# A change to a kernel

A Trainium2 kernel in raw Bass. Each change is traced through the code before it is run; then its result is given, and at the end why.

## The inputs

From the reference program:

~~~python
D_MODEL = 1024
BATCH = 1
SEQ = 256
DEPTH = 1
MEM_LEN = 256
MEM_HEADS = 4
MEM_HEAD_DIM = D_MODEL // MEM_HEADS
A_HEADS = 8
A_HEAD_DIM = 64
A_WIDTH = A_HEADS * A_HEAD_DIM
MOBA_BLOCK = 256
MOBA_TOPK = 3
B_HEADS = 4
B_QK_DIM = 64
B_V_DIM = 2 * B_QK_DIM
B_QK_WIDTH = B_HEADS * 2 * B_QK_DIM
B_WIDTH = B_HEADS * B_V_DIM
MIX_WIDTH = A_WIDTH + B_WIDTH
IN_WIDTH = 3 * A_WIDTH + 2 * B_QK_WIDTH + B_WIDTH
IN_SPLITS = [A_WIDTH, 2 * A_WIDTH, 3 * A_WIDTH, 3 * A_WIDTH + B_QK_WIDTH, 3 * A_WIDTH + 2 * B_QK_WIDTH]
N_ATT_HEADS = A_HEADS + B_HEADS
REL_BUCKETS = 32
REL_MAX_DIST = 128
D_FF = -(-8 * D_MODEL // (3 * 256)) * 256
Q_BLOCK = 128
EPS = 1e-6
NEG_INF = -1e30
DEPTH_2 = 2
HEAD_DIM = 64
ATTN_Q_HEADS = 8
ATTN_KV_HEADS = 2
ATTN_GROUP = ATTN_Q_HEADS // ATTN_KV_HEADS
WINDOW = 128
ATTN_BLOCK = 128
ROPE_THETA = 10000.0
ATTN_WIDTH = ATTN_Q_HEADS * HEAD_DIM
KV_WIDTH = ATTN_KV_HEADS * HEAD_DIM
CONV_WIDTH = D_MODEL // 2
SHORT_CONV_K = 3
GLA_HEADS = 4
def setup_inputs(seed=0):
    out = dict(first_inputs(seed))
    for name, value in second_inputs(seed + 1).items():
        if name != "x":
            out[name + "_2"] = value
    return out
def setup_inputs(seed=0):
    import zlib
    import numpy as np
    out = dict(_drawn_inputs(seed))
    spreads = {}
    factors = {'moba_out_g': 3.037,
     'diff_subln_g': 3.437,
     'cross_norm_g': 8.0,
     'mem_norm_g': 8.0,
     'ffn_norm_g': 3.022,
     'ffn_conv_b_2': 3.083,
     'ple_norm_2': 5.677,
     'hy_q_norm_2': 8.0,
     'hy_k_norm_2': 8.0,
     'gla_gate_bias_2': 2.961,
     'gla_o_norm_2': 3.019,
     'hy_sinks_2': 6.493}
    for name, (base, spread) in spreads.items():
        noise = np.random.default_rng([zlib.crc32(name.encode()), seed]).standard_normal(out[name].shape)
        drawn = base * np.exp(spread * noise) if base else spread * noise
        out[name] = __import__('jax').numpy.asarray(drawn.astype(out[name].dtype))
    for name, factor in factors.items():
        out[name] = (out[name] * factor).astype(out[name].dtype)
    return out
~~~

## The kernel

This version passes the check below. Parts that the changes do not touch are left out, as marked.

~~~python
from contextlib import ExitStack
import math
import numpy as np
import concourse.bass as bass
from concourse import mybir
F32 = mybir.dt.float32
F32R = mybir.dt.float32r
I32 = mybir.dt.int32
U8 = mybir.dt.uint8
ALU = mybir.AluOpType
ACT = mybir.ActivationFunctionType
AX_X = mybir.AxisListType.X
P = 128
T = 256
TT = T // P
DM = 1024
KT = DM // P
FF = 2816
FT = FF // P
U = 3
# ... lines 21 to 33 left out
PAIRS = FT // 2
LAG = 2
# ... lines 36 to 57 left out
FIRST, COUNT, FIRST_OUT = {}, {}, {}
_c = _o = 0
for _name, _k, _outputs in PHASES:
    FIRST[_name], COUNT[_name], FIRST_OUT[_name] = _c, _k, _o
# ... lines 62 to 83 left out
class Counts:
    def __init__(self, engine):
        self.engine, self.taken, self.sent = engine, {}, {}
        self.per_turn = {}
    def next(self, sem, events=1):
        self.taken[sem] = self.taken.get(sem, 0) + events
        return self.taken[sem]
    def one(self, sem):
        self.sent[sem] = self.sent.get(sem, 0) + 1
        return 1
# ... lines 94 to 122 left out
def program(nc, io, out):
    with ExitStack() as stack:
        place = {"at": (nc.sbuf_base + 31) // 32 * 32}
        def at(name, offset, shape, dtype=F32):
            return nc.alloc_sbuf_tensor_at(name, [P] + shape, dtype, offset=offset)
# ... lines 128 to 133 left out
        W_AT = place["at"]
# ... lines 135 to 141 left out
        def tiles_at(name, offset, tiles):
            first = offset % 32 // 4
            room = at(name, offset // 32 * 32, [tiles * T + 8], F32R)
            return room[:, first:first + tiles * T].rearrange("p (k t) -> p k t", t=T)
        def parts_at(name, offset):
            first = offset % 32 // 4
# ... lines 148 to 199 left out
        H = place["at"]
        H_SIZE = 52 * 1024 + 256
        TR = H + H_SIZE
        TR_SIZE = 17 * 1024 + 512
        assert TR + TR_SIZE <= nc.sbuf_usable_end, (TR + TR_SIZE, nc.sbuf_usable_end)
        KB = 1024
        MOVED = (DISTANCE - (H - W_AT)) % 256
        qkv = at("qkv", H, [20, T])
        v_tok = at("v_tok", H + 24 * KB, [TT, DM])
# ... lines 209 to 211 left out
        mem_v = (at("mem_v_hi", H + 16 * KB, [TT, DM], F32R), at("mem_v_lo", H + 24 * KB, [TT, DM], F32R))
        probs_m = tuple(tiles_at(name, start + DISTANCE, KT).rearrange("p (h a) t -> p h (a t)", a=2)
                        for name, start in (("probs_m_hi", H + 44 * KB), ("probs_m_lo", TR)))
        att_b = at("att_b", H + 12 * KB, [TT, 4 * P])
        bias_tab = at("bias_tab", TR, [ATT_HEADS, 2 * P])
        mem_k = tuple(tiles_at(name, TR + DISTANCE + offset * KB, KT) for name, offset in (("mem_k_hi", 8), ("mem_k_lo", 0)))
        still = at("still", TR + 12 * KB, [T])
# ... lines 219 to 230 left out
        gated_z = at("gated_z", TR, [2, U, T])
        gate_z, up_z = gated_z[:, 0, :, :], gated_z[:, 1, :, :]
        gate_act = at("gate_act", TR + 6 * KB, [U, T])
        hid = at("hid", TR + 9 * KB, [U, T])
        CONV_T = 2 + T
        conv_in = at("conv_in", TR, [2, 2, CONV_T])
        conv_out = at("conv_out", TR + 4128, [2, 2, T])
        conv_gelu = at("conv_gelu", TR + 4128 + 4 * KB, [2, T])
        conv_hid = at("conv_hid", TR + 4128 + 6 * KB, [2, T])
        conv_tap = at("conv_tap", B_AT, [2, 2, T])
        p_hi, p_lo = (tiles_at(name, H + MOVED + offset * KB, 2) for name, offset in (("p_hi", 46), ("p_lo", 48)))
        p_in = at("p_in", H + 50 * KB + 256, [2, T])
# ... lines 243 to 248 stand in the diff
        hy_cos = at("hy_cos", H + 19 * KB, [5, T])
        hy_kmean = at("hy_kmean", H + 24 * KB, [T])
        hy_krough = at("hy_krough", H + 25 * KB, [T])
        hy_knewton = at("hy_knewton", TR + 4128, [T])
# ... lines 253 to 257 left out
        hy_conv_in = at("hy_conv_in", TR, [4, CONV_T])
        hy_conv = at("hy_conv", TR + 4128, [4, T])
        hy_att = at("hy_att", TR + 4128 + 4 * KB, [4, T])
        hy_sink = at("hy_sink", TR + 4128 + 8 * KB, [2, 8])
        hy_qscale = at("hy_qscale", TR + 4128 + 8 * KB + 64, [2, 8])
        hy_qmean, hy_qrough, hy_qnewton = (at(name, TR + 4128 + 8 * KB + 128 + 64 * i, [TT * 8]) for i, name in enumerate(
            ("hy_qmean", "hy_qrough", "hy_qnewton")))
        rstd_mem_sq = at("rstd_mem_sq", TR + 12 * KB + 512, [T])
        rope_i = at("rope_i", TR + 14 * KB, [T], I32)
        hy_eps = at("hy_eps", TR + 15 * KB, [T])
        rope_a = at("rope_a", TR + 15 * KB, [T])
        rope_n = at("rope_n", TR + 16 * KB, [T])
        rope_r = at("rope_r", TR + 12 * KB, [2, T])
        gla = at("gla", H, [24, T])
        gla_v = at("gla_v", H + 24 * KB, [TT, DM])
# ... lines 273 to 276 left out
        gla_w = [at("gla_w0", H + 46 * KB, [4, T]), at("gla_w1", TR + 8 * KB, [4, T])]
        gla_lr = at("gla_lr", H + 50 * KB, [T])
        gla_o = at("gla_o", TR, [8, T])
        gla_z = at("gla_z", TR + 12 * KB, [4, T])
        gla_wlr = at("gla_wlr", TR + 16 * KB, [KT, 16])
        gla_q = at("gla_q", TR, [4, TT, 3 * P // 2])
        gla_up = at("gla_up", COS_AT, [512])
        gla_ot = at("gla_ot", TR + 8 * KB, [TT, DM])
        o_square, o_rstd = row_sum[:, 0, :], row_rec[:, 1, :]
        o_mean, o_rough, o_newton = row_max[:, 0, :], neg_max[:, 0, :], row_rec[:, 0, :]
        gla_wlr_both = at("gla_wlr_both", TR + 16 * KB + 512, [KT, LR_ROWS], F32R)
# ... lines 288 to 290 left out
        G = [g_banks[:, i, :] for i in range(U)]
        D = [d_banks[:, i, :] for i in range(4)] + [g_banks[:, U, :]]
# ... lines 293 to 295 left out
        def sem(name):
            return stack.enter_context(nc.semaphore(name))
        loaded = [sem(f"loaded{i}") for i in range(U)]
        hi_done, lo_done = sem("hi_done"), sem("lo_done")
        piece_loaded = [sem(f"piece_loaded{i}") for i in range(4)]
        piece_hi, piece_lo, got_table = sem("piece_hi"), sem("piece_lo"), sem("got_table")
        chunk_done, evicted = sem("chunk_done"), sem("evicted")
        full_dve, full_act = sem("full_dve"), sem("full_act")
        att_full, att_drained = sem("att_full"), sem("att_drained")
        drained_dve, drained_act = sem("drained_dve"), sem("drained_act")
        x_ready, x_gated = sem("x_ready"), sem("x_gated")
        x_hi_done, x_split = sem("x_hi_done"), sem("x_split")
        sq_done, sq_total, sq_for_pe, att_squared = sem("sq_done"), sem("sq_total"), sem("sq_for_pe"), sem("att_squared")
        mean_done, rough_done = sem("mean_done"), sem("rough_done")
        max_done, exp_done, probs_done = sem("max_done"), sem("exp_done"), sem("probs_done")
        mixed_ready = sem("mixed_ready")
        bank_hi = sem("bank_hi")
        lam_dots_done, lam_exp_done = sem("lam_dots_done"), sem("lam_exp_done")
        act_done, tap_done, conv_done = sem("act_done"), sem("tap_done"), sem("conv_done")
        hid_done, hid_hi_done, hid_split = sem("hid_done"), sem("hid_hi_done"), sem("hid_split")
        p_hi_done, p_split = sem("p_hi_done"), sem("p_split")
        angles_done, rope_done, qk_gained, qk_rotated, sink_done = (
            sem(s) for s in ("angles_done", "rope_done", "qk_gained", "qk_rotated", "sink_done"))
        bias_row = sem("bias_row")
        scales_ready, heads_squared = sem("scales_ready"), sem("heads_squared")
        level_read = sem("level_read")
        hy_half_lo = sem("hy_half_lo")
        lr_full, lr_hi_done, lr_split, o_squared = sem("lr_full"), sem("lr_hi_done"), sem("lr_split"), sem("o_squared")
        lr_ready, logit_done, soft_done, decay_done, expo_done, level_ready, gla_scores_done, silu_done = (
            sem(s) for s in ("lr_ready", "logit_done", "soft_done", "decay_done", "expo_done", "level_ready",
                             "gla_scores_done", "silu_done"))
        got_x = [sem(f"got_x{i}") for i in range(KT // 2)]
        got_const, got_par, got_conv, got_mem, got_bias, got_small, got_rope, got_p, got_gla, got_swap, got_kswap = (sem(s) for s in (
            "got_const", "got_par", "got_conv", "got_mem", "got_bias", "got_small", "got_rope", "got_p", "got_gla", "got_swap", "got_kswap"))
        still_ready, ones_ready = sem("still_ready"), sem("ones_ready")
        half_done, half_evicted = sem("half_done"), sem("half_evicted")
# ... lines 332 to 337 stand in the diff
                return name[:, i:i + 1]
            c = PCOL[name] + i
            return par[:, c:c + 1]
        def weights_of(part, c, slot, cols=slice(0, CHUNK)):
            at_col = start_col(c)
            return part[:, slot, at_col + cols.start:at_col + cols.stop]
# ... lines 344 to 385 left out
        def _(sp):
            count = Counts(sp)
            def load(c, slot):
                if reused(c):
                    sp.wait_ge(lo_done, c - (U - 1))
                sp.dma_start(raw[:, slot, :], io["weights"][bass.ds(c, 1)].rearrange("o p c -> p (o c)")).then_inc(loaded[slot], 16)
            def swap_quarters(tiles):
                for i in range(4):
                    there, here = i * 32, (i ^ 1) * 32
                    sp.dma_start(hy_swap[there:there + 32, tiles, :], hy_qk[here:here + 32, tiles, :]).then_inc(got_swap, 16)
            def stream(first, last):
                count.each(last - first, lambda i, im: load(i + first, (im + first) % U))
            sp.dma_start(par[:, 0:N_PARAM], io["par"][:, 0:N_PARAM]).then_inc(got_par, 16)
            for i in range(PIECES[0]):
                landed = loaded[0] if i == PIECES[0] - 1 else piece_loaded[i]
                sp.dma_start(raw[:, 0, piece(0, i)], io["weights"][0][:, piece(0, i)]).then_inc(landed, 16)
            sp.dma_start(onehot[0:N_BUCKETS + 1, :], io["onehot"]).then_inc(got_table, 16)
            sp.dma_start(table[0:N_BUCKETS, :], io["rel_bias_table"]).then_inc(got_table, 16)
            for i in range(PIECES[1]):
                landed = loaded[1] if i == PIECES[1] - 1 else piece_loaded[PIECES[0] - 1 + i]
                sp.dma_start(raw[:, 1, piece(1, i)], io["weights"][1][:, piece(1, i)]).then_inc(landed, 16)
            load(2, 2)
            sp.dma_start(const[:], io["const"]).then_inc(got_const, 16)
            lambdas = io["diff_lambda"].rearrange("l a b -> (l a b)").partition_broadcast(P)
            sp.dma_start(lam_in[:].rearrange("p a b -> p (a b)"), lambdas).then_inc(got_small, 16)
            sp.dma_start(sinks[:], io["hy_sinks_2"].rearrange("l h -> (l h)").partition_broadcast(P)).then_inc(got_small, 16)
            for c in range(3, 5):
                load(c, c % U)
            sp.dma_start(mem_t[:], io["mem_t"]).then_inc(got_mem, 16)
            sp.wait_ge(drained_act, 1)
            copies = bias_rows[0:ATT_HEADS, :].unsqueeze(1).broadcast_to([ATT_HEADS, SKEW, N_DIST])
            sp.dma_start(bias_dram.rearrange("s (h c) -> h s c", h=ATT_HEADS), copies).then_inc(bias_stored, 16)
            load(5, 5 % U)
            load(6, 6 % U)
            sp.wait_ge(bias_stored, 16)
            width = ATT_HEADS * N_DIST
            step = P // SKEW
            for r in (0, 4, 1, 5, 2, 6, 3, 7):
                skewed = bass.AP(bias_dram.tensor, P - 1 - r, [[width - step, SKEW], [N_DIST, ATT_HEADS], [1, 2 * P]])
                sp.dma_start(bias_tab[r:P:step], skewed).then_inc(got_bias, 16)
            stream(7, FIRST["up0"] + U)
            sp.dma_start(par[:, CONV_COL:N_PCOLS], io["par"][:, CONV_COL:N_PCOLS]).then_inc(got_conv, 16)
            sp.dma_start(rope_i[:], io["positions_2"].rearrange("b s -> (b s)").partition_broadcast(P)).then_inc(got_rope, 16)
            stream(FIRST["up0"] + U, FIRST["hy_in"] + 7)
            sp.wait_ge(evicted, FIRST_OUT["hy_in"] + 2)
            swap_quarters(slice(0, 4))
            sp.wait_ge(qk_gained, 1)
# ... lines 433 to 435 left out
            sp.wait_ge(qk_rotated, 1)
            for i in range(2):
                sp.dma_start(hy_kswap[(1 - i) * 64:(2 - i) * 64, :], hy_qk[i * 64:(i + 1) * 64, 4, :]).then_inc(got_kswap, 16)
            stream(FIRST["hy_in"] + 9, FIRST["ffn1"] + FT)
            sp.dma_start(p_in[:], io["p_t"][0]).then_inc(got_p, 16)
            stream(FIRST["ffn1"] + FT, FIRST["gla_in"])
            sp.dma_start(gla_wlr[:], io["gla_w_lr"]).then_inc(got_gla, 16)
            sp.dma_start(gla_up[0:UP_ROWS, :], io["gla_up"]).then_inc(got_gla, 16)
# ... lines 444 to 449 stand in the diff
            for i, (part, tokens) in enumerate(parts):
                sp.wait_ge(x_gated, GATED + i + 1)
                sp.dma_start(out[:, part, tokens], x[:, part, tokens]).then_inc(out_stored, 16)
            sp.wait_ge(out_stored, 16 * (len(parts) + 1))
        @block.tensor
        def _(pe):
# ... lines 456 to 458 left out
            def acquire(b):
                if b in free_at:
                    pe.wait_ge(*free_at[b])
# ... lines 462 to 467 left out
            def mm(out, lhsT, rhs, start=True, stop=True):
                return pe.matmul(out, lhsT, rhs, start=start, stop=stop, skip_group_check=True)
            def turn(out, src, n=P):
                return pe.transpose(out, src, ident[0:n, 0:n])
            def chunk(name, j, jm, moving, fresh=False, between=None, at_k=None, order=range(KT), in_d=None, half=None):
                c, n = j + FIRST[name], j + FIRST_OUT[name]
                slot, bank = (FIRST[name] + jm) % U, G[(FIRST_OUT[name] + jm) % U]
# ... lines 475 to 479 left out
                if in_d is not None:
                    bank = D[in_d]
                    acquire(in_d)
# ... lines 483 to 485 left out
                for k in order:
# ... lines 487 to 496 left out
                    for f in range(2):
                        cols = slice(k * 2 * P + f * P, k * 2 * P + (f + 1) * P)
                        to = bank[:, f * T:(f + 1) * T]
                        mm(to, weights_of(w_hi, c, slot, cols), moving[0][:, k, :], k == order[0] and f == 0, False)
                        mm(to, weights_of(w_hi, c, slot, cols), moving[1][:, k, :], False, False)
                        last = mm(to, weights_of(w_lo, c, slot, cols), moving[0][:, k, :], False, k == order[-1])
# ... lines 503 to 506 left out
            def chunk_halves(name, j, moving):
                c, n = j + FIRST[name], j + FIRST_OUT[name]
                slot = c % U
                pe.wait_ge(lo_done, c + 1)
                pe.wait_ge(evicted, n - (U - 1))
                acquire(STAT)
                for f, (bank, done) in enumerate(((G[n % U], half_done), (D[STAT], chunk_done))):
                    for k in range(KT):
                        cols = slice(k * 2 * P + f * P, k * 2 * P + (f + 1) * P)
                        to = bank[:, 0:T]
                        mm(to, weights_of(w_hi, c, slot, cols), moving[0][:, k, :], k == 0, False)
                        mm(to, weights_of(w_hi, c, slot, cols), moving[1][:, k, :], False, False)
                        last = mm(to, weights_of(w_lo, c, slot, cols), moving[0][:, k, :], False, k == KT - 1)
                    last.then_inc(done, 1)
                free_at[STAT] = (evicted, n + 1)
            def chunk_tokens(name, j, x_parts, half, between=None, at_k=None):
                c, n = j + FIRST[name], j + FIRST_OUT[name] - half
                slot = c % U
                pe.wait_ge(lo_done, c + 1)
                for t in range(TT):
# ... lines 527 to 529 left out
                    for i in range(KT // 2):
                        if t * KT // 2 + i == at_k:
                            between()
                        k, cols = half * (KT // 2) + i, slice(i * 4 * P, (i + 1) * 4 * P)
                        x_hi, x_lo = (part[:, k, t * P:(t + 1) * P] for part in x_parts)
                        mm(to, x_hi, weights_of(w_hi, c, slot, cols), k == 0, False)
# ... lines 536 to 544 stand in the diff
                    to = D[f // 2][:, (f % 2) * T:(f % 2 + 1) * T]
                    cols = slice(h * DM + f * P, h * DM + (f + 1) * P)
                    m_hi, m_lo = (tile_at(m, k0 + h) for m in moving)
                    mm(to, weights_of(w_hi, c, slot, cols), m_hi, first and h == 0 and f % 2 == 0, False)
                    mm(to, weights_of(w_hi, c, slot, cols), m_lo, False, False)
                    last = mm(to, weights_of(w_lo, c, slot, cols), m_hi, False, final and h == 1)
                    if final and h == 1 and f in (1, 3, 5) and to_x:
                        fill(f // 2, last, full_dve, x_ready)
                last.then_inc(chunk_done, 1)
                if final and to_x:
                    fill(3, None, None, x_ready)
            def parts_sum(to, first=True):
                mm(to, ones_r[:], sum_hi, first, False)
                return mm(to, ones_r[:], sum_lo, False, True)
            def plain_sum(squares=SQUARES, bank=STAT):
                pe.wait_ge(sq_total, count.next(sq_total))
                acquire(bank)
                fill(bank, mm(D[bank][:, 0:T], ones, squares[0][:, 0:T]), full_dve, mean_done)
            def norm_sum(bank=STAT):
                pe.wait_ge(sq_total, count.next(sq_total))
                acquire(bank)
# ... lines 566 to 741 left out
            def ffn(moving):
                count.each(FT, gated_chunk)
                def body(j, jm):
                    pe.wait_ge(hid_split, count.next(hid_split, 2))
                    first, final = (isinstance(j, int) and j == end for end in (0, COUNT["down0"] - 1))
                    chunk_k(j + FIRST["down0"], (FIRST["down0"] + jm) % U, (hid_hi, hid_lo), j * 2, first, final, True)
                count.each(COUNT["down0"], body)
            def conv_ffn(layer, moving):
                name = f"ffn{layer}"
                assert (FIRST_OUT[name] - 1) % U == 0
                def up(p, u):
                    place = up_place(p, u)
                    slot = (FIRST[name] + (place if isinstance(p, int) else u - LAG)) % U
# ... lines 755 to 775 left out
                def down(d):
                    place = down_place(d)
                    slot = (FIRST[name] + (place if isinstance(d, int) else 2 * LAG + 2)) % U
                    pe.wait_ge(hid_split, count.next(hid_split))
                    first, final = (isinstance(d, int) and d == end for end in (0, PAIRS - 1))
# ... lines 781 to 802 left out
            def query_sums(t):
                tokens = slice(t * P, (t + 1) * P)
                mm(D[3][:, t * 8:(t + 1) * 8], hy_eps[0:1, tokens], ones[0:1, 0:8], t == 0, False)
                for f in range(4):
                    last = mm(D[3][:, t * 8 + 2 * f:t * 8 + 2 * f + 2], hy_rot[:, f, tokens], half_ones[:, 0:P:64], False, True)
                return last
            def sums_and_values():
                fill(3, query_sums(1), full_dve, mean_done)
                pe.wait_ge(evicted, FIRST_OUT["hy_in"] + 3)
                acquire(1)
# ... lines 813 to 828 left out
            def first_hy_out():
                c, bank = FIRST["hy_out"], D[0]
                pe.wait_ge(lo_done, c + 1)
                acquire(0)
# ... lines 833 to 846 left out
                            last = product(k, w_hi, 1, f, stop=k == pairs[-1][1])
                last.then_inc(chunk_done, 1)
            first_hy_out()
            for j in range(1, COUNT["hy_out"]):
                chunk("hy_out", j, j % U, HO, in_d=j, half=hy_half_lo if j == 1 else None)
# ... lines 852 to 863 stand in the diff
                c, n = j + FIRST[name], j + FIRST_OUT[name]
                if 0 in tiles:
                    pe.wait_ge(lo_done, c + 1)
                    pe.wait_ge(evicted, n - (U - 1))
                for k in tiles:
# ... lines 869 to 875 left out
                if KT - 1 in tiles:
# ... lines 877 to 882 left out
            def scores_across():
                pe.wait_ge(level_ready, count.next(level_ready))
                acquire(0)
# ... lines 886 to 888 left out
            def low_rank(tiles):
                for k in tiles:
# ... lines 891 to 893 left out
            def low_rank_ahead():
                pe.wait_ge(lr_split, count.next(lr_split))
                acquire(0)
# ... lines 897 to 959 left out
            for h in range(4):
                acquire(h)
# ... lines 962 to 967 left out
            def turn_gla(heads):
                for h in heads:
                    acquire(h)
                    for f in range(2):
                        for t in range(TT):
                            last = turn(D[h][:, f * T + t * P:f * T + (t + 1) * P], gla_ot[:, t, (2 * h + f) * P:(2 * h + f + 1) * P])
                    last.then_inc(full_dve, 1)
                    free_at[h] = (x_split, count.taken[x_split] + 2 * (h + 1))
            gla_chunk(10)
            chunk("gla_in", 11, 11 % U, GLA, between=lambda: turn_gla(range(4)), at_k=1)
# ... lines 978 to 983 stand in the diff
            count.per_turn = {s: 16 for s in loaded}
            def fn(out, in_, func=ACT.Copy, **kw):
                return act.activation(out, in_, func, **kw)
            def split_hi(c, slot):
                if isinstance(c, int) and c >= CHUNKS:
                    return
                act.wait_ge(loaded[slot], count.next(loaded[slot], 16))
                if reused(c):
                    act.wait_ge(chunk_done, c - (U - 1))
                fn(weights_of(w_hi, c, slot), raw[:, slot, :]).then_inc(hi_done, 1)
# ... lines 994 to 999 left out
            def hi_parts(moving, first, src, gains=None):
                for f in range(len(src)):
                    scale = {} if gains is None else {"scale": gains[f]}
                    fn(moving[0][:, first + f, :], src[f], **scale).then_inc(x_hi_done, 1)
# ... lines 1004 to 1061 left out
            for i in range(KT // 2):
                act.dma_start(x[:, 2 * i:2 * i + 2, :], io["x_t"][:, 2 * i:2 * i + 2, :]).then_inc(got_x[i], 16)
# ... lines 1064 to 1198 left out
            def queries_and_keys(i):
                act.wait_ge(chunk_done, FIRST["hy_in"] + i + 1)
                bank = G[(FIRST_OUT["hy_in"] + i) % U]
                tiles = slice(2 * i, min(2 * i + 2, 5))
                fn(flat(hy_rot[:, tiles, :]), bank[:, 0:(tiles.stop - tiles.start) * T], ACT.Square).then_inc(sq_for_pe, 1)
# ... lines 1204 to 1266 left out
            def conv_ffn(layer, ple_moving):
# ... lines 1268 to 1318 left out
                fn(flat(p_hi), flat(p_in)).then_inc(p_hi_done, 1)
# ... lines 1320 to 1322 left out
                prep(x_ready, ple_moving, "ple_norm_2", (layer - 1) * KT)
                ahead(f"proj{layer}", 0, 0)
                gate = f"gate{layer}"
                ahead(gate, 0, 0)
                rough_rstd()
                act.preload_act_table(ACT.Sigmoid)
                for j in range(COUNT[gate] - 1):
# ... lines 1330 to 1335 stand in the diff
                    if layer == 1:
                        act.wait_ge(x_gated, count.next(x_gated))
                        prep_pair(GLA, "mix_norm_2", KT, x, j)
                for f in range(2):
                    if f == 1 and layer == 2:
                        act.wait_ge(half_evicted, count.next(half_evicted))
                        fn(ple_sig[:, 1, 1, 0:P], ple_z[:, 1, 1, 0:P], ACT.Sigmoid).then_inc(act_done, 1)
                        act.wait_ge(evicted, out_count(gate, 3))
                        fn(ple_sig[:, 1, 1, P:T], ple_z[:, 1, 1, P:T], ACT.Sigmoid).then_inc(act_done, 1)
# ... lines 1345 to 1349 left out
                    fn(ple_sig[:, 1, f, :], ple_z[:, 1, f, :], ACT.Sigmoid).then_inc(act_done, 1)
                    if layer == 1:
                        act.wait_ge(x_gated, count.next(x_gated))
                        hi_parts(GLA, 6 + f, [x[:, 6 + f, :]], [pcol("mix_norm_2", KT + 6 + f)])
                if layer == 1:
# ... lines 1355 to 1443 left out
        def _(dve):
            count = Counts(dve)
            def mul(out, a, b):
                return dve.tensor_tensor(out, a, b, ALU.mult)
            def add(out, a, b):
                return dve.tensor_tensor(out, a, b, ALU.add)
            def sub(out, a, b):
                return dve.tensor_tensor(out, a, b, ALU.subtract)
            def fused(out, a, scalar, b, op0, op1):
                return dve.scalar_tensor_tensor(out, a, scalar, b, op0, op1)
            def split_lo(c, slot):
# ... lines 1455 to 1457 left out
                sub(weights_of(w_lo, c, slot), raw[:, slot, :], weights_of(w_hi, c, slot).bitcast(F32)).then_inc(lo_done, 1)
# ... lines 1459 to 1463 left out
            def lo_parts(moving, first, src, gains=None):
                for f in range(len(src)):
                    dve.wait_ge(x_hi_done, count.next(x_hi_done))
                    hi, lo = moving[0][:, first + f, :].bitcast(F32), moving[1][:, first + f, :]
                    if gains is None:
                        sub(lo, src[f], hi).then_inc(x_split, 1)
# ... lines 1470 to 1479 left out
            def refine(to, width=T, m=mean_sq, r=rough, n=newton):
# ... lines 1481 to 1485 left out
                mul(n, n, r).then_inc(dve_own, count.one(dve_own))
# ... lines 1487 to 1502 left out
            def halve_in_parts():
# ... lines 1504 to 1509 left out
                sub(sum_lo, total, sum_hi.bitcast(F32)).then_inc(sq_total, 1)
# ... lines 1511 to 1514 left out
            def evict(name, j, jm, to, scale=rstd, split=True):
                mul(to, bank_of(name, j, jm), over(scale[:], 2)).then_inc(evicted, count.one(evicted))
# ... lines 1517 to 1539 left out
            def piece_to_lo(c, i):
# ... lines 1541 to 1546 left out
                sub(weights_of(w_lo, c, c, cols), raw[:, c, cols], weights_of(w_hi, c, c, cols).bitcast(F32)).then_inc(lo_done if last else piece_lo, 1)
# ... lines 1548 to 1562 left out
            def turned_scale(to, scale=rstd):
                dve.wait_ge(got_const, 16)
                mul(as_tiles(mean_sq[:, 0:T], P), as_tiles(scale[:], P), over(ident, TT)).then_inc(dve_own, count.one(dve_own))
# ... lines 1566 to 1577 left out
            for j in range(W_IN_Q):
                first_chunk(j)
                if j == 1:
                    dve.wait_ge(got_small, count.next(got_small, 16 * 2))
                    mul(lam_mul[:], lam_in[:, 0::2, :], lam_in[:, 1::2, :]).then_inc(dve_own, count.one(dve_own))
# ... lines 1583 to 1615 left out
            def pair_lo(name, j, parts):
                dve.wait_ge(bank_hi, count.next(bank_hi))
                hi, lo = (flat(part[:, 2 * j:2 * j + 2, :]) for part in parts)
                sub(lo, G[(FIRST_OUT[name] + j) % U][:], hi.bitcast(F32)).then_inc(evicted, count.one(evicted))
# ... lines 1620 to 1625 left out
            def probs_lo(h):
                dve.wait_ge(bank_hi, count.next(bank_hi))
                sub(probs_m[1][:, h, :], D[h % 2][:], probs_m[0][:, h, :].bitcast(F32)).then_inc(drained_dve, count.one(drained_dve))
# ... lines 1629 to 1655 left out
            dve.tensor_scalar(mean_sq[:, T:2 * T], D[1][:, T:2 * T], 1.0 / DM, EPS, ALU.mult, ALU.add).then_inc(mean_done, count.one(mean_done))
# ... lines 1657 to 1675 left out
            mul(att_a[:], att_a[:], over(mean_sq[:, 0:T], 4)).then_inc(mixed_ready, count.one(mixed_ready))
            refine(o_rstd, 8, o_mean, o_rough, o_newton)
            for t in range(TT):
                mul(as_tiles(att_b[:, t, :], P), as_tiles(D[2 + t][:], P), along(o_rstd[:, t * 4:(t + 1) * 4], P)).then_inc(drained_dve, count.one(drained_dve))
# ... lines 1680 to 1704 left out
            for b in range(4):
                dve.wait_ge(full_dve, count.next(full_dve))
                mul(scores_mem[:, b:8:4, :], as_tiles(D[b][:]), over(rstd_mem[:], 2)).then_inc(drained_dve, count.one(drained_dve))
# ... lines 1708 to 1710 left out
            mul(as_tiles(neg_max[:, 0, :], 4), as_tiles(row_max[:, 0, :], 4), along(q_negated[:], 4)).then_inc(max_done, 1)
# ... lines 1712 to 1729 left out
            def hidden_lo(j, jm, ring):
                dve.wait_ge(hid_hi_done, count.next(hid_hi_done))
                dve.wait_ge(hid_done, count.sent[hid_done])
                sub(tile_at(hid_lo, j), ring[:, jm % U, :], tile_at(hid_hi, j).bitcast(F32)).then_inc(hid_split, 1)
# ... lines 1734 to 1785 left out
            def gated_hid(j, jm):
                dve.wait_ge(act_done, count.next(act_done))
                dve.wait_ge(evicted, j + (FIRST_OUT["up0"] + 1))
                mul(hid[:, jm % U, :], gate_act[:, jm % U, :], up_z[:, jm % U, :]).then_inc(hid_done, count.one(hid_done))
            def gated_body(j, jm):
# ... lines 1791 to 1793 left out
                mul(gated_z[:, :, jm, :], bank_of("up0", j, jm), over(rstd[:], 2)).then_inc(evicted, count.one(evicted))
# ... lines 1795 to 1818 left out
            fused(hy_eps[:], D[2][:, 0:T], 64.0 * EPS / DM, hy_eps[:], ALU.mult, ALU.add).then_inc(hy_eps_done, 1)
            fused(mean_sq[:, 0:T], D[2][:, 0:T], 1.0 / DM, rstd[:], ALU.mult, ALU.mult).then_inc(dve_own, count.one(dve_own))
            dve.wait_ge(dve_own, count.sent[dve_own])
            mul(mean_sq[:, 0:T], mean_sq[:, 0:T], rstd[:]).then_inc(dve_own, count.one(dve_own))
# ... lines 1823 to 1825 left out
            mul(rstd_mem[:], rstd_mem[:], rstd[:]).then_inc(dve_own, count.one(dve_own))
# ... lines 1827 to 1831 left out
            mul(hy[:, 5, :], G[(FIRST_OUT["hy_in"] + 2) % U][:, T:2 * T], rstd_mem[:]).then_inc(evicted, count.one(evicted))
            dve.wait_ge(rope_done, 1)
            mul(hy_cos[:], hy_qk[:], over(cos_t[:], 5)).then_inc(dve_own, count.one(dve_own))
# ... lines 1835 to 1840 left out
            mul(rstd_mem_sq[:], rstd_mem[:], rstd_mem[:]).then_inc(dve_own, count.one(dve_own))
            dve.wait_ge(got_swap, 16 * 8)
            mul(hy_swap[:], hy_swap[:], over(sin_t[:], 5)).then_inc(dve_own, count.one(dve_own))
# ... lines 1844 to 1852 left out
            for t, cols in score_tiles(hy_scores, lambda maps, c: over(window[:, c], len(maps)), scale=1.0):
                dve.tensor_reduce(row_max[:, t, :], hy_scores[:, :, cols], AX_X, ALU.max).then_inc(dve_own, count.one(dve_own))
                dve.wait_ge(dve_own, count.sent[dve_own])
                mul(row_max[:, t, :], row_max[:, t, :], hy_qscale[:, t, :]).then_inc(dve_own, count.one(dve_own))
# ... lines 1857 to 1860 left out
                sub(hy_sink[:, t, :], sinks[:], row_max[:, t, :]).then_inc(max_done, 1)
# ... lines 1862 to 1884 left out
            for i in range(2):
# ... lines 1886 to 1896 left out
                tiles = hy_conv[:, 2 * i:2 * i + 2, :]
                mul(tiles, tiles, hy[:, 6 + 2 * i:8 + 2 * i, :]).then_inc(mixed_ready, count.one(mixed_ready))
# ... lines 1899 to 1903 left out
            for half, done in ((slice(0, CHUNK // 2), hy_half_lo), (slice(CHUNK // 2, CHUNK), lo_done)):
                sub(weights_of(w_lo, c, c % U, half), raw[:, c % U, half], weights_of(w_hi, c, c % U, half).bitcast(F32)).then_inc(done, 1)
            ahead("hy_out", 0, 0)
            dve.wait_ge(x_gained, 1)
            mul(x[:], x[:], over(rstd[:], KT)).then_inc(dve_own, count.one(dve_own))
            dve.wait_ge(dve_own, count.sent[dve_own])
            residual("hy_out", F1, "ffn_norm_2", split_first=False)
            def conv_ffn(layer, ple_moving):
# ... lines 1912 to 1917 left out
                def feed(p, u):
                    dve.wait_ge(chunk_done, up_place(p, u) + (FIRST[name] + 1))
                    mul(conv_in[:, u, :, 2:2 + T], as_tiles(up_bank(p, u)), over(rstd[:], 2)).then_inc(evicted, count.one(evicted))
# ... lines 1921 to 1928 left out
                def hidden():
                    dve.wait_ge(act_done, count.next(act_done))
                    mul(conv_hid[:], conv_gelu[:], conv_out[:, 1, :, :]).then_inc(hid_done, count.one(hid_done))
                def hidden_low(p):
                    dve.wait_ge(hid_hi_done, count.next(hid_hi_done))
                    dve.wait_ge(hid_done, count.sent[hid_done])
                    sub(two_tiles_at(hid_lo, p), flat(conv_hid), two_tiles_at(hid_hi, p).bitcast(F32)).then_inc(hid_split, 1)
# ... lines 1936 to 1979 left out
                sub(flat(p_lo), flat(p_in), flat(p_hi).bitcast(F32)).then_inc(p_split, 1)
                from_down(c, ple_moving, "ple_norm_2", (layer - 1) * KT, split_first=True)
                gate = f"gate{layer}"
                ahead(f"proj{layer}", 0, 0)
                def finish(j):
                    dve.wait_ge(act_done, count.next(act_done))
                    m, pair = ple_mul[:, j % 2, :, :], x[:, 2 * j:2 * j + 2, :]
                    mul(m, ple_sig[:, j % 2, :, :], as_tiles(D[j][:])).then_inc(drained_dve, count.one(drained_dve))
                    dve.wait_ge(drained_dve, count.sent[drained_dve])
                    add(pair, pair, m).then_inc(x_gated, count.one(x_gated))
                token_norm()
                for j in range(COUNT[gate] - 1):
                    evict(gate, j, j % U, ple_z[:, j % 2, :, :])
                    finish(j)
                    if layer == 1:
# ... lines 1995 to 2000 stand in the diff
                def half_evict(f):
                    if f == 0:
                        dve.wait_ge(half_done, count.next(half_done))
                    else:
                        dve.wait_ge(chunk_done, FIRST[gate] + COUNT[gate])
                    bank = (G[(FIRST_OUT[gate] + 3) % U], D[STAT])[f]
                    mul(ple_z[:, 1, f, :], bank[:, 0:T], rstd[:]).then_inc((half_evicted, evicted)[f], 1)
                def half_finish(f):
# ... lines 2009 to 2011 left out
                    mul(m, ple_sig[:, 1, f, :], D[3][:, f * T:(f + 1) * T]).then_inc(own, count.one(own))
# ... lines 2013 to 2015 left out
                if layer == 1:
                    add_squares(0, 2)
                half_finish(0)
                if layer == 2:
                    dve.wait_ge(chunk_done, FIRST[gate] + COUNT[gate])
# ... lines 2021 to 2030 stand in the diff
                half_evict(1)
                count.one(evicted)
                if layer == 1:
                    lo_parts(GLA, 6, [x[:, 6, :]], [pcol("mix_norm_2", KT + 6)])
                half_finish(1)
                if layer == 1:
# ... lines 2037 to 2057 left out
            def exponents(i):
# ... lines 2059 to 2061 left out
                if i <= len(LEVELS):
# ... lines 2063 to 2066 left out
                    if level == 1:
                        sub(to[:, :, 1, :], s[:, :, 1, :], middle).then_inc(decay_done, 1)
# ... lines 2069 to 2071 left out
                    else:
                        sub(to[:, :, 1, :], s[:, :, 1, :], middle).then_inc(dve_own, count.one(dve_own))
                    sub(to[:, :, 0, :], middle, s[:, :, 0, :]).then_inc(decay_done, 1)
# ... lines 2075 to 2077 left out
                for c in range(2):
                    sub(e4[:, :, c, :], s4[:, :, c, 63:64].broadcast_to([P, 4, 64]), s4[:, :, c, :]).then_inc(dve_own, count.one(dve_own))
# ... lines 2080 to 2083 left out
            def decayed(i):
# ... lines 2085 to 2088 left out
                if i > len(LEVELS):
                    mul(gla_w[0][:, :, 0:P], gla[:, 4:8, 0:P], e[:, :, 0:P]).then_inc(dve_own, count.one(dve_own))
                    mul(gla_w[0][:, :, P:2 * P], gla_q[:, :, 1, 0:P], e[:, :, P:2 * P]).then_inc(level_ready, count.one(level_ready))
# ... lines 2092 to 2097 left out
                if i == len(LEVELS):
                    to = gla_q[:, :, :, P:FINEST].rearrange("p h t c -> p (h t) c")
                    mul(to, queries[:, :, :, 0], factors[:, :, :, 0]).then_inc(level_ready, count.one(level_ready))
# ... lines 2101 to 2103 left out
                mul(to[:, :, 0, :], k[:, :, 0, :], ev[:, :, 0, :]).then_inc(dve_own, count.one(dve_own))
                mul(right, queries, factors).then_inc(level_ready, count.one(level_ready))
# ... lines 2106 to 2129 left out
            mul(gla_lr[0:LR_ROWS, :], D[0][0:LR_ROWS, 0:T], rstd[0:LR_ROWS, :]).then_inc(lr_ready, 1)
# ... lines 2131 to 2133 left out
            mul(rstd_sq, rstd[:], rstd[:]).then_inc(dve_own, count.one(dve_own))
# ... lines 2135 to 2181 left out
            def gate_head(h):
# ... lines 2183 to 2185 left out
                mul(gla_o[:, 2 * h:2 * h + 2, :], gla[:, 16 + 2 * h:18 + 2 * h, :], as_tiles(D[h][:])).then_inc(mixed_ready, count.one(mixed_ready))
# ... lines 2187 to 2194 left out
            mul(o_newton, o_newton, o_rough).then_inc(dve_own, count.one(dve_own))
# ... lines 2196 to 2212 left out
            sub(weights_of(w_lo, c, c % U, first_half), raw[:, c % U, first_half], weights_of(w_hi, c, c % U, first_half).bitcast(F32)).then_inc(dve_own, count.one(dve_own))
# ... lines 2214 to 2220 left out
            sub(weights_of(w_lo, c, c % U, second_half), raw[:, c % U, second_half], weights_of(w_hi, c, c % U, second_half).bitcast(F32)).then_inc(lo_done, 1)
# ... lines 2222 to 2256 left out
def layout(inputs):
# ... lines 2258 to 2267 left out
        both = np.stack([gate.reshape(KT, P, FT, P), up.reshape(KT, P, FT, P)], axis=3)
# ... lines 2269 to 2278 left out
    weights = {
# ... lines 2280 to 2303 left out
def kernel(**inputs):
# ... lines 2305 to 2309 left out
    io = {name: nc.dram_tensor(name, a.shape, mybir.dt.from_np(a.dtype), kind="ExternalInput").ap() for name, a in arrays.items()}
# ... lines 2311 to 2314 left out
~~~

## The check

Each version is built for the chip and then run in the instruction-level simulator with its race detector on. The run must end, and the outputs must be finite and agree with the reference within bounds. A version can fail by a data race, a semaphore race, a deadlock, NaN or inf, wrong values, a read of memory that it has not written, or a refusal by the build. The simulator fills memory that was never written with NaN and refuses most reads of bytes that still belong to an earlier tile.

## Change 1, to the kernel above

~~~diff
--- before.py
+++ after.py
@@ -243,6 +243,10 @@
         ple_z = at("ple_z", TR, [2, 2, T])
         ple_sig = at("ple_sig", TR + 4 * KB, [2, 2, T])
         ple_mul = at("ple_mul", TR + 8 * KB, [2, 2, T])
+        TAIL = TR + 13 * KB + (W_AT - TR) % 256
+        tail_hi = at("tail_hi", TAIL, [2, P], F32R)
+        tail_lo = at("tail_lo", TAIL + KB, [2, P], F32R)
+        tail_raw = at("tail_raw", TAIL + 2 * KB, [2, P])
         hy = at("hy", H, [18, T])
         hy_v = at("hy_v", H + 18 * KB, [TT, P])
         hy_qk = at("hy_qk", H + 39 * KB, [5, T])
@@ -332,6 +336,7 @@
         hy_eps_done, conv_tapped, x_gained = sem("hy_eps_done"), sem("conv_tapped"), sem("x_gained")
         bias_stored, masked_row, out_stored = sem("bias_stored"), sem("masked_row"), sem("out_stored")
         cleared = sem("cleared")
+        got_tail, tail_hi_done, tail_split, tail_done = (sem(s) for s in ("got_tail", "tail_hi_done", "tail_split", "tail_done"))
         act_own, dve_own, pool_own = sem("act_own"), sem("dve_own"), sem("pool_own")
         def pcol(name, i=0):
             if not isinstance(name, str):
@@ -444,6 +449,8 @@
             sp.dma_start(level_mask_f[:], io["level_mask"]).then_inc(got_gla, 16)
             stream(FIRST["gla_in"], FIRST["ffn2"] + FT)
             sp.dma_start(p_in[:], io["p_t"][1]).then_inc(got_p, 16)
+            last_tile = io["weights"][FIRST["proj2"]].rearrange("p (h c) -> p h c", h=2)[:, :, DM - P:DM]
+            sp.dma_start(tail_raw[:], last_tile).then_inc(got_tail, 16)
             stream(FIRST["ffn2"] + FT, CHUNKS)
             parts = [(slice(0, 2), ALL_TOKENS), (slice(2, 4), ALL_TOKENS), (slice(4, 6), ALL_TOKENS), (slice(6, 7), ALL_TOKENS),
                      (slice(7, 8), TOKEN_HALVES[0])]
@@ -536,9 +543,9 @@
                         mm(to, x_hi, weights_of(w_lo, c, slot, cols), False, False)
                         last = mm(to, x_lo, weights_of(w_hi, c, slot, cols), False, k == KT - 1)
                 last.then_inc(chunk_done, 1)
-            def chunk_k(c, slot, moving, k0, first, final, to_x):
+            def chunk_k(c, slot, moving, k0, first, final, to_x, tiles=KT):
                 pe.wait_ge(lo_done, c + 1)
-                order = [(h, f) for f in range(KT) for h in range(2)] if final else [(h, f) for h in range(2) for f in range(KT)]
+                order = [(h, f) for f in range(tiles) for h in range(2)] if final else [(h, f) for h in range(2) for f in range(KT)]
                 for h, f in order:
                     if first and h == 0 and f % 2 == 0:
                         acquire(f // 2)
@@ -852,12 +859,21 @@
             def embedding(layer, moving):
                 pe.wait_ge(p_split, count.next(p_split))
                 c = FIRST[f"proj{layer}"]
-                chunk_k(c, c % U, (p_hi, p_lo), 0, True, True, False)
+                chunk_k(c, c % U, (p_hi, p_lo), 0, True, True, False, KT if layer == 1 else KT - 1)
                 for b in range(4):
                     fill(b, None, None, drained_dve)
                 for j in range(COUNT[f"gate{layer}"] - 1):
                     chunk(f"gate{layer}", j, j % U, moving, fresh=j == 0, between=plain_sum, at_k=6 if j == 0 else None)
                 chunk_halves(f"gate{layer}", COUNT[f"gate{layer}"] - 1, moving)
+            def last_tile():
+                pe.wait_ge(tail_split, 1)
+                acquire(0)
+                to = D[0][:, 0:T]
+                for h in range(2):
+                    mm(to, tail_hi[:, h, :], p_hi[:, h, :], h == 0, False)
+                    mm(to, tail_hi[:, h, :], p_lo[:, h, :], False, False)
+                    last = mm(to, tail_lo[:, h, :], p_hi[:, h, :], False, h == 1)
+                last.then_inc(tail_done, 1)
             conv_ffn(1, F1)
             embedding(1, P1)
             def part_chunk(name, j, moving, tiles):
@@ -978,6 +994,7 @@
             residual("gla_out", GO)
             conv_ffn(2, F2)
             embedding(2, P2)
+            last_tile()
         @block.scalar
         def _(act):
             count = Counts(act)
@@ -1330,6 +1347,9 @@
                     act.wait_ge(evicted, out_count(gate, j))
                     fn(flat(ple_sig[:, j % 2, :, :]), flat(ple_z[:, j % 2, :, :]), ACT.Sigmoid).then_inc(act_done, 1)
                     ahead(gate, j + 1, (j + 1) % U)
+                    if layer == 2 and j == 1:
+                        act.wait_ge(got_tail, 16)
+                        fn(tail_hi[:], tail_raw[:]).then_inc(tail_hi_done, 1)
                     if layer == 1 and j == 1:
                         act.wait_ge(got_gla, count.next(got_gla, 16 * 3))
                         fn(gla_wlr_hi, gla_wlr[:]).then_inc(lr_hi_done, 1)
@@ -1995,6 +2015,9 @@
                         dve.wait_ge(x_gated, count.sent[x_gated])
                         prep_pair(GLA, "mix_norm_2", KT, x, j)
                 ahead(gate, 3, 0)
+                if layer == 2:
+                    dve.wait_ge(tail_hi_done, 1)
+                    sub(tail_lo[:], tail_raw[:], tail_hi[:].bitcast(F32)).then_inc(tail_split, 1)
                 if layer == 1:
                     dve.wait_ge(lr_hi_done, count.next(lr_hi_done))
                     sub(gla_wlr_lo, gla_wlr[:], gla_wlr_hi.bitcast(F32)).then_inc(lr_split, 1)
@@ -2021,10 +2044,11 @@
                     for i, tokens in enumerate(TOKEN_HALVES):
                         mul(ple_z[:, 1, 1, tokens], D[STAT][:, tokens], rstd[:, tokens]).then_inc((half_evicted, evicted)[i], 1)
                     ahead(gate, 3, 0)
+                    dve.wait_ge(tail_done, 1)
                     for i, tokens in enumerate(TOKEN_HALVES):
                         dve.wait_ge(act_done, count.next(act_done))
                         m = ple_mul[:, 1, 1, tokens]
-                        mul(m, ple_sig[:, 1, 1, tokens], D[3][:, T + tokens.start:T + tokens.stop]).then_inc(dve_own, count.one(dve_own))
+                        mul(m, ple_sig[:, 1, 1, tokens], D[0][:, tokens]).then_inc(dve_own, count.one(dve_own))
                         dve.wait_ge(dve_own, count.sent[dve_own])
                         add(x[:, 7, tokens], x[:, 7, tokens], m).then_inc(x_gated, count.one(x_gated))
                     return
~~~

### Trace

1. The hunks, in order.
- Allocation: `TAIL`, with `tail_hi`, `tail_lo` (F32R) and `tail_raw` (F32), each [128, 2, 128], 1024 bytes per partition.
- Semaphores `got_tail`, `tail_hi_done`, `tail_split`, `tail_done`.
- SP: one DMA of chunk `FIRST["proj2"]`, columns 896:1024 of each half, into `tail_raw`.
- PE `chunk_k`: argument `tiles` bounds f in the final order.
- PE `embedding`: layer 2 passes tiles = 7; new `last_tile` writes `D[0][:, 0:T]`.
- PE: `last_tile()` is called after `embedding(2, P2)`.
- ACT: at layer 2, j = 1, copy `tail_raw` to `tail_hi`.
- DVE: at layer 2, `tail_lo = tail_raw - tail_hi`.
- DVE: wait on `tail_done`; the last two products read `D[0][:, tokens]` in place of `D[3][:, T + ...]`.

2. Placement. With r = (W_AT - TR) % 256 in 0..255, `TAIL` = TR + 13312 + r. The buffers are `tail_hi` at 13312+r..14336+r, `tail_lo` at 14336+r..15360+r, and `tail_raw` at 15360+r..16384+r. The highest end is 16639, under `TR_SIZE` = 17920. `W_AT` starts from a multiple of 32; the lines that move `place` afterwards are left out. These bytes are shared with other names, among them `gla_ot` (8192..16384), `gla_z` (12288..16384), `gla_wlr` (16384..16896, touched when r > 0), `rope_a`, `hy_eps`. The tenants during `conv_ffn(2)` are `conv_in` (0..4128), `conv_out`, `conv_gelu`, `conv_hid` (10272..12320) and `ple_z/sig/mul` (0..12288), all below 13312.

3. Does the `tail_raw` DMA land on bytes that the GLA phase still reads? SP issues it after `stream(FIRST["gla_in"], FIRST["ffn2"] + FT)`. Let F = `FIRST["ffn2"]`. The last load is c = F+21 and waits `lo_done >= c - 2` = F+19, so chunk F+18 has been split. `split_hi(F+18)` waited `chunk_done >= F+16`, and `split_lo` of that chunk stands in DVE's layer-2 `conv_ffn`. The readers of `gla_ot` and `gla_wlr` are PE transposes in `turn_gla`, inside `gla_in` chunk 11, and the layer-1 ACT and DVE splits. The Trainium skill, TensorE: Matmul & The Clock Gate, states that matmuls complete in program order, so `chunk_done` of an ffn2 chunk covers those transposes. The ACT and DVE readers fed semaphores (`lr_split`, `x_split`) that PE waited on before ffn2. The readers of `gla_z` are left out. `sp.wait_ge(lo_done, c - (U - 1))` closes this for the printed accesses.

4. Shape and content of the DMA. `chunk_k` uses `cols = slice(h * DM + f * P, ...)` for h in 0, 1, so a chunk row is 2048 columns. The view "p (h c) -> p h c" with `DM - P:DM` gives [128, 2, 128], which is f = 7 for each h. Both sides are float32, so no cast is needed on the SP queue. `got_tail` has one DMA and one wait for 16.

5. Writers before readers. ACT waits `got_tail` 16, then writes `tail_hi` as F32R, the same form as `fn(flat(p_hi), flat(p_in))`. DVE waits `tail_hi_done` 1, which also carries the DMA's landing, and writes `tail_lo`. PE waits `tail_split` 1, so both halves are written before the matmuls. Every new semaphore has one increment in layer 2 only. Earlier tenants of 13312..15360 were last used in the GLA phase, before ACT and DVE reach layer 2's gate loop through many semaphore hand-offs.

6. `chunk_k` with tiles = 7. The order is (0,0),(1,0),(0,1),...,(0,6),(1,6). `acquire(f // 2)` and the start flag fire at f = 0, 2, 4, 6, so all four banks are still acquired and started. `to_x` is False, so no `fill` inside depends on f = 7. `last` is now the (1,6) w_lo matmul and `chunk_done` still rises once, leaving the counts unchanged. `D[3][:, T:2T]` is no longer written by `embedding` in layer 2. Who reads it? `finish(j)` runs j = 0, 1, 2 (`COUNT[gate] - 1` = 3, from `out_count(gate, 3)`) on D[0..2]. `half_finish(0)` reads `D[3][:, 0:T]`, tile 6, which is written. `half_finish(1)` lies after the `return` for layer 2. No printed read of the unwritten half remains.

7. Is D[0] free when `last_tile` overwrites it? `embedding` calls `fill(b, None, None, drained_dve)` for b = 0..3, and `acquire(0)` waits on `free_at[0]`. The body of `fill` is left out. By its use it records the `drained_dve` count that `finish(0)`'s `mul` sends. A second chain is printed. `chunk_halves` waits `evicted >= n - 2` with n = `FIRST_OUT[gate]` + 3, that is evict(0). Its `acquire(STAT)` adds nothing about D[0]. So the order rests on `acquire(0)`. The gate chunks use G banks, and `plain_sum` and `chunk_halves` use STAT. `D[STAT]` is written while `finish(0..2)` and `half_finish(0)` need D[0..3], so STAT is index 4, `g_banks[:, U, :]`. After `finish(0)` nobody else reads D[0] until the new products.

8. Accumulation. The first matmul (h = 0) has start set. The Trainium skill, PSUM — Partial Sum Buffer, says such a matmul clears the written-bits of the whole bank and leaves the data. The next five add onto columns 0:256. Columns 256:512 lose their bits, but nothing accumulates there again. The terms hi·hi, hi·lo, lo·hi over h = 0, 1 match `chunk_k` with `k0` = 0. Operands are lhsT [128,128] and rhs [128,256], output 1 KiB in one bank. `p_hi` and `p_lo` were ordered by `p_split` and are not rewritten after layer 2.

9. Bank collisions. While PE writes D[0], DVE may read D[3] (`half_finish(0)`), G (`half_evict(0)`) and `D[STAT]`, all other banks; ACT reads only SBUF. The D[0] reads stand behind `dve.wait_ge(tail_done, 1)`, whose increment is attached to the last matmul. `tokens` of 0:128 and 128:256 select tile 7's columns, matching `x[:, 7, tokens]`.

10. Cycles of waits.
- ACT waits `got_tail` at j = 1. SP issued that DMA long before, ahead of the loads that the proj2 and gate2 chunks need, and the DMA adds no wait on SP.
- DVE waits `tail_hi_done` after its j loop. `finish(2)` already needed ACT's sigmoid of j = 2, which follows the j = 1 copy in ACT's stream.
- PE waits `tail_split` only after all gate chunks are issued. DVE sends it before `half_finish(0)`, needing only chunks 0..2 and whatever `ahead(gate, 3, 0)` waits on, unchanged.
- DVE waits `tail_done` after sending both evictions, and PE needs nothing from DVE past `tail_split` and `free_at[0]`.
The waits form no cycle.

11. Neighbours on the same engine. The new DVE `sub` reads `tail_hi` from ACT and `tail_raw` from the DMA, nothing a DVE neighbour has just written. The ACT copy shares no bytes with the sigmoid (0..8192) or the weight split. No block and no wait was removed.

12. Weighing. The counts, values, flags and shapes hold, and no fault certain on every schedule was found. The riskiest new accesses are two. One is the DMA into `tail_raw` over `gla_ot` and `gla_z`, closed by `sp.wait_ge(lo_done, c - (U - 1))` for chunk F+21. The other is the overwrite of D[0], closed by `acquire(0)` on the `drained_dve` count set in `embedding`. Remaining doubt lies in left-out lines: `fill`, the readers of `gla_z`, and the placement of F32R matmul operands at `TAIL`. The version is expected to pass.

Verdict before the run: it passes the check (chance of passing: 85 in 100).

### Result

The version passed the check. It also gave the right result on a Trainium2 chip.

## Why change 1 passed

A near version failed with a data race:

~~~text
PsumBankConflict: PSUM bank conflict (core 0): DVE READ(d) and the earlier PE WRITE(d) both use PSUM bank 7, partitions 0-31, and nothing orders them: the earlier instruction is PE instruction #8298 and engine DVE is only synchronized with PE instructions through #8268.
Prior Instruction I-6715 :  PE Matmult out=[dt.float32@d_set+1792:[[2048, 128], [1, 256]]] in=[dt.float32r@p_hi_130_set+260:[[520, 128], [1, 256]], dt.float32r@tail_lo_137_set+128:[[256, 128], [1, 128]]] start_tensor_calc=False stop_tensor_calc=True tile_size=(128, 128) tile_position=(0, 0)  update:S[tail_done]++1
[cut]
~~~

From that version to this one:

~~~diff
--- before.py
+++ after.py
@@ -868,7 +868,8 @@
             def last_tile():
                 pe.wait_ge(tail_split, 1)
-                to = D[3][:, T:2 * T]
+                acquire(0)
+                to = D[0][:, 0:T]
                 for h in range(2):
-                    mm(to, tail_hi[:, h, :], p_hi[:, h, :], False, False)
+                    mm(to, tail_hi[:, h, :], p_hi[:, h, :], h == 0, False)
                     mm(to, tail_hi[:, h, :], p_lo[:, h, :], False, False)
                     last = mm(to, tail_lo[:, h, :], p_hi[:, h, :], False, h == 1)
@@ -2048,5 +2049,5 @@
                         dve.wait_ge(act_done, count.next(act_done))
                         m = ple_mul[:, 1, 1, tokens]
-                        mul(m, ple_sig[:, 1, 1, tokens], D[3][:, T + tokens.start:T + tokens.stop]).then_inc(dve_own, count.one(dve_own))
+                        mul(m, ple_sig[:, 1, 1, tokens], D[0][:, tokens]).then_inc(dve_own, count.one(dve_own))
                         dve.wait_ge(dve_own, count.sent[dve_own])
                         add(x[:, 7, tokens], x[:, 7, tokens], m).then_inc(x_gated, count.one(x_gated))
~~~

The riskiest place is the PSUM bank that `last_tile` writes. Its six matmuls are released by `tail_split`, which DVE sends before it goes on to `half_finish(0)` and reads `D[3][:, 0:T]`. No wait orders that read against the tail matmuls.

The near version wrote `to = D[3][:, T:2 * T]`. Its message names the last tail matmul (`tail_lo`, `p_hi`, `update:S[tail_done]++1`) at `d_set+1792`, which is 3·512 + 256, the upper half of `D[3]`. The DVE reader is cut from the message; the printed lines leave `half_finish(0)`, because the two final products stand behind `dve.wait_ge(tail_done, 1)`. The gap of 30 from #8268 to #8298 matches the 24 matmuls that follow `half_done` in `chunk_halves` plus the six tail matmuls. The columns are disjoint, but the rule, from the message and from the Trainium skill, PSUM — Partial Sum Buffer, is that two engines must be ordered per bank and quadrant, whatever the addresses. That page reports an error status and wrong data on the chip; the near version on a chip: not run.

In the original kernel `chunk_k` finished all of `D[3]` before the gate chunks whose semaphores DVE waits on.

The passing version writes `D[0][:, 0:T]`. `acquire(0)` orders the write after `finish(0)`'s read, `tail_done` orders the new reads after it, and `h == 0` starts a fresh group so that tile 0's old sum is overwritten.

The trace in hindsight. Step 7 was wrong to conclude that the order on `D[0]` rests on `acquire(0)` alone: `finish(0)` waits on `drained_dve` for its own `mul` before DVE sends `tail_split`, so `pe.wait_ge(tail_split, 1)` also orders the overwrite. Step 9 decided it: it listed the banks DVE can read while the tail matmuls run, `D[3]` in `half_finish(0)` among them, and found none to be `D[0]`. Steps 7 and 8 supplied `acquire(0)` and the start flag. Step 7 rested on the left-out body of `fill` and on an inferred index 4 for `STAT`; step 3 rested on the left-out readers of `gla_z`; step 2 on the left-out lines that move `place`. The run with the race detector raised none of these, and the right result on the chip settles the placement of the F32R operands at `TAIL` for this run.

To carry over. When a matmul group is moved later in the TensorE stream, list every PSUM read or write of another engine that no wait orders before the group's release or after its completion semaphore, and compare banks, not column ranges. If the group moves to a drained bank, check the wait on that bank's last reader and the start flag on the first matmul.
